# A change to a kernel

A Trainium2 kernel in raw Bass. Each change is traced through the code before it is run; then its result is given, and at the end why.

## The inputs

From the reference program:

~~~python
D_MODEL = 1024
BATCH = 1
SEQ = 512
DEPTH = 2
MEM_LEN = 256
EPS = 1e-6
NEG_INF = -1e30
FORCE_SCORE = 1e4
POOL_WIDTH = D_MODEL // 2
POOL_WINDOWS = (2, 4, 8, 16)
POOL_GROUPS = len(POOL_WINDOWS)
POOL_GROUP_DIM = POOL_WIDTH // POOL_GROUPS
DN_WIDTH = D_MODEL - POOL_WIDTH
DN_HEAD_DIM = 128
DN_HEADS = DN_WIDTH // DN_HEAD_DIM
DN_CONV = 4
DN_CHUNK = 64
A_SIZES = (POOL_WIDTH, DN_WIDTH, DN_WIDTH, DN_WIDTH, DN_WIDTH, DN_HEADS, DN_HEADS)
IN_A_COLS = POOL_WIDTH + 4 * DN_WIDTH + 2 * DN_HEADS
NSA_HEAD_DIM = 64
NSA_HEADS = D_MODEL // NSA_HEAD_DIM
NSA_GROUPS = 4
NSA_REP = NSA_HEADS // NSA_GROUPS
NSA_KV = NSA_GROUPS * NSA_HEAD_DIM
CMP_LEN = 32
CMP_STRIDE = 16
CMP_HIDDEN = 2 * NSA_HEAD_DIM
SLC_LEN = 64
SLC_TOP = 16
WINDOW = 512
NSA_QBLOCK = 32
C_SIZES = (D_MODEL, NSA_KV, NSA_KV, NSA_KV, NSA_KV, NSA_KV, NSA_KV, 3 * NSA_HEADS)
IN_C_COLS = D_MODEL + 6 * NSA_KV + 3 * NSA_HEADS
XA_HEADS = 4
XA_HEAD_DIM = D_MODEL // XA_HEADS
FF_DIM = 4 * D_MODEL
def setup_inputs(seed=0):
    out = dict(first_inputs(seed))
    for name, value in second_inputs(seed + 1).items():
        if name != "x":
            out[name + "_2"] = value
    return out
def setup_inputs(seed=0):
    import zlib
    import numpy as np
    out = dict(_drawn_inputs(seed))
    spreads = {}
    factors = {'c_pe_k': 8.0,
     'xa_ln': 8.0,
     'xa_mem_ln': 4.777,
     'a_q_gain_2': 8.0,
     'a_k_gain_2': 8.0,
     'a_sinks_2': 8.0,
     'b_conv_b_2': 8.0,
     'c_gamma_2': 8.0}
    for name, (base, spread) in spreads.items():
        noise = np.random.default_rng([zlib.crc32(name.encode()), seed]).standard_normal(out[name].shape)
        drawn = base * np.exp(spread * noise) if base else spread * noise
        out[name] = jnp.asarray(drawn.astype(out[name].dtype))
    for name, factor in factors.items():
        out[name] = (out[name] * factor).astype(out[name].dtype)
    return out
~~~

## The kernel

This version passes the check below. Parts that the changes do not touch are left out, as marked.

~~~python
from contextlib import ExitStack
import concourse.bass as bass
from concourse import mybir
F32 = mybir.dt.float32
U32 = mybir.dt.uint32
ALU = mybir.AluOpType
ACT = mybir.ActivationFunctionType
AX = mybir.AxisListType
P = 128
D = 1024
KB = D // P
T1 = 512
META = 16
T2 = T1 + META
MEM = 256
NTW = 256
# ... lines 17 to 69 left out
NORM = {}
def _norm(name, per, groups):
    global _b, _g
    before = list(NORM.values())[-1]["group0"] if NORM else 0
# ... lines 74 to 112 left out
def build(nc, x_dram, mem_in, meta_in, w_tiles, w_narrow, w_cmp, consts, pick_halves, params, out, stop=None):
    ctx = ExitStack()
    with ctx:
        def sb(name, shape, dt=F32):
            return ctx.enter_context(nc.sbuf_tensor(name, shape, dt))
        def sem(name):
            return ctx.enter_context(nc.semaphore(name))
        resid = sb("resid", [P, KB, T2])
        xn = sb("xn", [P, KB * T2])
        ring = [sb(f"ring{j}", [P, KB, NTW]) for j in range(2)]
        Z = sb("Z", [P, 32 * T2])
        AUX = sb("AUX", [P, 20 * T2])
        SCR = sb("SCR", [P, 12 * T2])
# ... lines 126 to 128 left out
        tiny = sb("tiny", [P, 288])
        PL = ctx.enter_context(nc.psum_tensor("PL", [P, 4, 512], F32))
        PX = ctx.enter_context(nc.psum_tensor("PX", [P, 4, 512], F32))
# ... lines 132 to 137 left out
        def blocks(buf, T, at=0, n=None):
            n = (buf.shape[1] // T - at) if n is None else n
            return buf[:, at * T:(at + n) * T].rearrange("p (b t) -> p b t", t=T)
        Z1, Z2 = blocks(Z, T1, 0, 32), blocks(Z, T2, 0, 32)
        X1, X2 = blocks(xn, T1, 0, 8), blocks(xn, T2, 0, 8)
        A1, A2 = blocks(AUX, T1, 0, 20), blocks(AUX, T2, 0, 20)
        S2 = blocks(SCR, T2, 0, 12)
        res1 = resid[:, :, META:T2]
        ident = K("ident")
        sq_buf, std_buf = S2[:, 4:8], S2[:, 8:10]
        acc_buf = S2[:, 0, :]
# ... lines 149 to 155 stand in the diff
        cmp_in = sem("cmp_in")
# ... lines 157 to 193 left out
        wq_sq, wq_sum, wq_root, wq_row, wq_vps, wq_v, wq_tab = (
# ... lines 195 to 203 stand in the diff
        conv_done, conv_act = sem("conv_done"), sem("conv_act")
# ... lines 205 to 224 left out
        N_S, N_BANK = 4, 3
        Sbuf = [SCR[:, 512 * j:512 * (j + 1)] for j in range(N_S)]
# ... lines 227 to 229 left out
        pt_bank = [PX[:, 3, :], PL[:, 1, :], PL[:, 3, :]]
# ... lines 231 to 243 left out
        padded_cmp = AUX[:, 8192:9344]
        gates = AUX[:, 9344:9536].rearrange("p (i g) -> p i g", i=4)
        gate_rows = AUX[:, 9536:10048]
        cPT = [AUX[0:64, 512 * j:512 * (j + 1)] for j in range(2)]
        cmp_m, cmp_s = tiny[:, 216:224], tiny[:, 224:232]
        NCMP = 31
        NSA = [("cmp", 0)]
        for _pr in range(8):
            for _a, _b in ((3, 0), (2, 1)):
                for _br in range(2):
                    NSA += [("job", _pr, _i, _e, _br) for _i in (_a, _b) for _e in range(2)]
# ... lines 255 to 267 stand in the diff
            g, blk, swp = pr // 2, (12, 16)[br], (14, 18)[br]
            return (blk if g % 2 == e else swp) + g // 2
        QUADS = ["xq0", "xo0", "f10", "f20", "c_out", "xq1", "xo1", "f11", "f21",
# ... lines 271 to 275 left out
        HEADS["c_out"] = [(0, 3), (3, 4)]
# ... lines 277 to 307 left out
        def quad_work(name):
            kind, h = quad_kind(name), LIN[name]["T"] // 2
            buf, at = {"Ain": (AUX, 8704), "Aout": (AUX, 6016), "B_in": (AUX, 6016), "B_out": (AUX, 8 * T2 + 5120),
# ... lines 311 to 369 left out
        def swap_of(b):
            return 0 if b >= 8 else 1 + b // 4
# ... lines 372 to 415 left out
        nm = [tiny[:, 249 + 8 * j:250 + 8 * j] for j in range(N_S)]
        sm = [tiny[:, 250 + 8 * j:251 + 8 * j] for j in range(N_S)]
        es = [tiny[:, 251 + 8 * j:252 + 8 * j] for j in range(N_S)]
        rc = [tiny[:, 252 + 8 * j:253 + 8 * j] for j in range(N_S)]
# ... lines 420 to 464 left out
        SH = [[SCR[:, 1552 + 256 * e + 128 * j:1680 + 256 * e + 128 * j] for j in range(2)] for e in range(2)]
# ... lines 466 to 478 left out
        HG_STATES = [t for t in HG_OUTPUTS if t[1] < NT2 - 1]
# ... lines 480 to 595 left out
        def _(sp):
            def load(n, j):
# ... lines 598 to 604 stand in the diff
                    sp.wait_ge(lin_done, 4 * i + 2 * j - 2)
                    load(2 * i + j, j)
            s, v = layer_done(len(LAYERS) - 1)
            for b in range(0, KB, 2):
                sp.wait_ge(s, v - 6 + b if s is psum_free else v)
                sp.dma_start(out[:, b:b + 2, :], res1[:, b:b + 2, :]).then_inc(out_sem, 16)
            sp.wait_ge(out_sem, 16 * KB // 2)
        @block.tensor
        def _(pe):
# ... lines 614 to 620 left out
            def norm(name, ready=()):
                src, dst, gain, inv, T = norm_spec(name)
                N = NORM[name]
                G = N["groups"]
# ... lines 625 to 639 left out
                if G == 1:
                    rows, lhs = P, lambda b: K("ones")
                if G > 1:
                    rows, lhs, pick = G, lambda b: K("sum_row", 7 - b // N["per"], 7 - b // N["per"] + G), K("pick")
# ... lines 644 to 739 left out
            def row_spread(name, g):
                N = NORM[name]
                G = N["groups"]
# ... lines 743 to 750 left out
            def attention(name):
# ... lines 752 to 761 left out
                def turn(n):
                    job, J = jobs[n], J0 + n
                    pe.wait_ge(sc_nrm, J + 1)
                    if J >= N_BANK:
                        pe.wait_ge(pt_sb, J - N_BANK + 1)
                    nq = job["nq"]
                    for c, (k0, kn, _) in enumerate(job["chunks"]):
                        mm = pe.transpose(pt_bank[J % N_BANK][0:kn, P * c:P * c + nq], Sbuf[J % N_S][0:nq, k0:k0 + kn],
                                          ident[0:nq, 0:nq])
                    mm.then_inc(pt_ps, 1)
                def values(n):
                    job, J = jobs[n], J0 + n
                    G = G0 + job["group"]
# ... lines 775 to 807 left out
                def turned(i):
                    blk, c = (8, 4)[i // 4], i % 4
                    if i >= 2:
                        pe.wait_ge(kv_sb, i - 1)
                    for h in range(H4):
                        mm = pe.transpose(PX[:, 1 + 2 * (i % 2), P * h:P * h + P], A1[:, blk + h, P * c:P * c + P], ident)
                    mm.then_inc(kv_ps, 1)
# ... lines 815 to 1015 left out
            def nsa():
# ... lines 1017 to 1060 left out
                for u in range(C_FIRST):
# ... lines 1062 to 1079 left out
                    if u >= 12:
# ... lines 1081 to 1095 stand in the diff
                    ps = sc_bank[n % 3]
                    if unit[-1] >= 3:
                        pe.wait_ge(na_max, unit[-1] - 2)
                    if NSA[n][0] == "cmp":
                        pr = NSA[n][1]
                        arrived(pr)
                        for i in range(4):
                            mm = pe.matmul(ps[:, 64 * i:64 * i + 64], Z1[:, pr, P * i:P * i + P],
                                           ck[:, pr // 2].rearrange("p e n -> p (e n)"), start=True, stop=True)
                        mm.then_inc(na_s, 1)
                        return
                    for n in unit:
                        _, pr, i, e, br = NSA[n]
# ... lines 1109 to 1123 stand in the diff
                        return
# ... lines 1125 to 1155 stand in the diff
                quadrants(n + "_in", prepared=n)
                L = LIN[n + "_z"]
                def gate_part(u, k0, k1):
# ... lines 1159 to 1162 left out
                    for k in range(k0, k1):
                        for c, a, e in halves(T2):
                            mm = pe.matmul(PL[:, 2 * h + c, 0:e - a], ring[t % 2][:, k, P * h:P * h + P], X2[:, k, a:e],
# ... lines 1166 to 1223 left out
                def turn(m):
                    nq, k0, k1 = w_span(m // 4)
                    if m:
                        pe.wait_ge(wa_pt, N_W * i + m)
                    for h in range(4):
                        if h % 2 == 0:
                            pe.wait_ge(*((wa_upper, N_W * i + m + 1) if h else (wa_nrm, inverted(i, m) + 1)))
                        for c, a in enumerate(range(k0, k1, P)):
                            kn = min(P, k1 - a)
                            mm = pe.transpose(PL[0:kn, c, nq * h:nq * h + nq], wS[m % N_WS][0:nq, h, P * c:P * c + kn],
                                              ident[0:nq, 0:nq])
                    mm.then_inc(wa_tps, 1)
                def values(m):
                    q_tile, g = m // 4, m % 4
                    nq, k0, k1 = w_span(q_tile)
                    pe.wait_ge(wa_pt, N_W * i + m + 1)
                    if m >= 2:
                        pe.wait_ge(wa_oc, N_W * i + m - 1)
                    for c, a in enumerate(range(k0, k1, P)):
                        kn = min(P, k1 - a)
                        pairs = wPT[m % 2][0:kn, c, 0:4 * nq].rearrange("p (x e t) -> p e x t", x=2, e=2)
                        for e in range(2):
                            mm = pe.matmul(PL[half(e), 2 + m % 2, 0:2 * nq].rearrange("p (x t) -> p x t", x=2),
                                           vdup[0:kn, a // P, g, 0:64], pairs[:, e], start=c == 0, stop=a + P >= k1)
                    mm.then_inc(wa_o, 1)
# ... lines 1249 to 1491 left out
        def _(act):
            own = [0]
            def step(ins):
                own[0] += 1
                ins.then_inc(act_step, 1)
                act.wait_ge(act_step, own[0])
# ... lines 1498 to 1509 left out
            def prepared_square(name, b):
                host, src, T = PREPARED_IN[name], norm_spec(name)[0], norm_spec(name)[-1]
# ... lines 1512 to 1518 stand in the diff
                        act.wait_ge(norm_sq_used, N["block0"])
# ... lines 1520 to 1526 stand in the diff
                    act.wait_ge(norm_sq_used, N["block0"] + b - 4)
                sq = sq_buf[:, (N["block0"] + b) % 4, 0:T] if b else acc_buf[:, 0:T]
                act.activation(sq, src[b], ACT.Square).then_inc(norm_sq, 1)
            def joined_squares(b):
# ... lines 1531 to 1536 left out
                for x in range(2):
# ... lines 1538 to 1541 left out
                    act.activation(sq, res1[:, b, :], ACT.Square,
                                   scale=Q("final_ln", b, b + 1) if x else 1.0).then_inc(norm_sq, 1)
            def final_root():
                N = NORM["final"]
                act.wait_ge(norm_sq_used, N["block0"] + 8)
                act.activation(factors("final"), PX[:, 1, :], ACT.Sqrt, scale=1.0 / D, bias=K("eps", 0, 1)).then_inc(norm_std, 1)
            def norm_root(name):
# ... lines 1549 to 1552 left out
                rows = P if N["groups"] == 1 else N["groups"]
# ... lines 1554 to 1568 left out
            def first_product(name, g):
# ... lines 1570 to 1573 left out
                act.activation(quad_work(name)[2 + n % 2], quad_bank(name, "m1"), ACT.Copy).then_inc(qd_c, 1)
# ... lines 1575 to 1594 left out
            def root(name):
                N, T = NORM[name], norm_spec(name)[-1]
                G = N["groups"]
# ... lines 1598 to 1603 left out
                def exps(n):
                    job, J = jobs[n], J0 + n
                    nq, b = job["nq"], J % N_S
                    act.wait_ge(sc_max, J + 1)
                    src, scale = sc_bank[J % N_BANK], job["scale"]
                    if J >= N_S:
                        act.wait_ge(pt_ps, J - N_S + 1)
                    act.activation(Sbuf[b][0:nq, 0:job["nk"]], src[0:nq, 0:job["nk"]], ACT.Exp, scale=scale,
                                   bias=nm[b][0:nq], accum_out=sm[b][0:nq]).then_inc(sc_exp, 1)
# ... lines 1613 to 1675 left out
                def turned(i):
                    c = i % 4
                    act.wait_ge(kv_ps, i + 1)
                    if i % 4 == 0:
                        act.wait_ge(norm_done, NORM["dn_qk"]["group0"] + (4 if i == 0 else 8))
                    for h in range(H4):
                        ins = act.activation((vtm, ktm)[i // 4][:, c, h, :], PX[:, 1 + 2 * (i % 2), P * h:P * h + P], ACT.Copy,
                                             scale=(beC, kdC)[i // 4][:, c, h:h + 1])
                    ins.then_inc(kv_sb, 1)
# ... lines 1685 to 1707 left out
            def memory(l, ready):
# ... lines 1709 to 1711 left out
                for j in range(2):
                    for q in range(2):
                        ps = t_step()
                        act.activation(xvt[:, j, 512 * q:512 * q + 512], ps, ACT.Copy).then_inc(t_sb, 1)
                attention(f"mem{l}")
                quadrants(f"xo{l}")
            def nsa(ready):
                norm("c", ready)
                for b in range(4):
# ... lines 1721 to 1730 left out
                    act.activation(strided[64:128, x, :, g + 1, :], every(Z1[64:128, 8 + b, :], 1), ACT.Copy).then_inc(t_sb, 1)
# ... lines 1732 to 1742 left out
                for n in range(8):
                    ps = t_step()
                    act.activation((vpad_s, vpad_w)[n // 4][:, n % 4, :, 64:128], ps[:, 0:256].rearrange("p (g c) -> p g c", g=4),
                                   ACT.Copy).then_inc(t_sb, 1)
# ... lines 1747 to 1752 left out
                    if n == 5:
                        ps = t_step()
                        for e in range(2):
                            r = slice(32 * e, 32 * e + 32)
                            ins = act.activation(cv[r, :, 64 * e:64 * e + 64], ps[r, 0:256].rearrange("p (g c) -> p g c", g=4),
                                                 ACT.Copy)
                        ins.then_inc(t_sb, 1)
                t_step()
                act.wait_ge(na_rows, 1)
                act.activation(gate_rows[0:48, :], gate_rows[0:48, :], ACT.Sigmoid).then_inc(t_sb, 1)
                for blk in (14, 18):
                    for b in range(2):
                        ps = t_step()
                        act.activation(Z1[:, blk + b, :], ps, ACT.Copy).then_inc(t_sb, 1)
                ps = t_step()
                step(act.activation(gates, ps[:, 0:192].rearrange("p (i g) -> p i g", i=4), ACT.Copy))
# ... lines 1769 to 1798 stand in the diff
                norm(n, ready)
# ... lines 1800 to 1807 left out
                act.activation(pair(qk_rows, T2), psb(PX[0:74], w_pair("sum", 0), T2), ACT.Sqrt, scale=1.0 / 64,
                               bias=K("eps", 0, 1)[0:74]).then_inc(wq_root, 1)
# ... lines 1810 to 1816 stand in the diff
                    d = vdup[:, 2 * x:2 * x + 2, :, :].rearrange("p k g c -> p (k g) c")
                    src = PX[:, at + x, :].rearrange("p (n c) -> p n c", c=64)
                    ins = act.activation(d[:, :, 0:64], src, ACT.Copy)
# ... lines 1820 to 1822 left out
                act.activation(vdup[0:META, 4, :, 0:64], src, ACT.Copy).then_inc(wq_v, 1)
# ... lines 1824 to 1829 left out
                for x in range(2):
                    for nq, t0, t1 in ((P, 0, 4), (META, 4, 5)):
                        rows = PX[0:nq, at, 74 * t0:74 * t1].rearrange("p (i r) -> p i r", r=74)[:, :, 64 * x:64 * x + 8]
# ... lines 1833 to 1837 left out
                for x in range(2):
                    act.wait_ge(wq_kn, 2 * i + x + 1)
                    act.dma_start(keyp[64:128, 2 * x, 1, :], Z2[0:64, 8 + x, :]).then_inc(key_half[x], 16)
                    act.dma_start(keyp[0:64, 2 * x + 1, 0, :], Z2[64:128, 8 + x, :]).then_inc(key_half[x], 16)
                    act.activation(keyp[0:64, 2 * x, 0, :], Z2[0:64, 8 + x, :], ACT.Copy)
                    act.activation(keyp[64:128, 2 * x + 1, 1, :], Z2[64:128, 8 + x, :], ACT.Copy).then_inc(wq_kd, 1)
                for u in range(3, 6):
                    open_gate(u)
                def exps(m):
                    nq, k0, k1 = w_span(m // 4)
                    j = m % N_WS
                    act.wait_ge(wa_sink, N_W * i + m + 1)
                    act.wait_ge(wa_max, N_W * i + m + 1)
                    for h in range(4):
                        S = wS[j][0:nq, h, 0:k1 - k0 + 1]
                        ins = act.activation(S, S, ACT.Exp, scale=-1.0, bias=w_nm[j][0:nq, h:h + 1],
                                             accum_out=w_sm[j][0:nq, h:h + 1])
                    ins.then_inc(wa_exp, 1)
                def turned(m):
                    nq, k0, k1 = w_span(m // 4)
                    act.wait_ge(wa_tps, N_W * i + m + 1)
                    if m >= 2:
                        act.wait_ge(wa_o, N_W * i + m - 1)
                    for c, a in enumerate(range(k0, k1, P)):
                        kn = min(P, k1 - a)
                        ins = act.activation(wPT[m % 2][0:kn, c, 0:4 * nq], PL[0:kn, c, 0:4 * nq], ACT.Copy)
                    ins.then_inc(wa_pt, 1)
# ... lines 1865 to 1946 left out
            def hgrn(ready):
# ... lines 1948 to 1956 left out
                for n, (j, q) in enumerate(CV_STEPS):
                    w = min(P, T2 - P * j)
                    act.wait_ge(vt_ps, 20 + n + 1)
                    act.activation(vt_c[0:w, j, 512 * q:512 * q + 512], PX[0:w, 2 + n % 2, :], ACT.Copy).then_inc(vt_sb, 1)
# ... lines 1961 to 1970 left out
                def output(h, c):
                    w = min(P, T2 - P * c)
                    m = HG_OUTPUTS.index((h, c))
                    act.wait_ge(hg_o, m + 1)
                    act.activation(Z2[:, h, P * c:P * c + w], PL[:, 1 + 2 * (m % 2), 0:w], ACT.Copy).then_inc(hg_osb, 1)
                def keys_turned(h):
                    act.wait_ge(hg_kt, h + 1)
                    act.activation(kTt[h % 2], PX[:, 2, :].rearrange("p (c t) -> p c t", c=4), ACT.Copy).then_inc(hg_ktsb, 1)
# ... lines 1979 to 1995 left out
                for m in range(30, 40):
                    output(*HG_OUTPUTS[m])
# ... lines 1998 to 2003 left out
                quadrants("C_out")
# ... lines 2005 to 2011 stand in the diff
            act.sem_inc(psum_free, 2)
            for k, layer in enumerate(LAYERS):
# ... lines 2014 to 2031 left out
        def _(dve):
# ... lines 2033 to 2036 left out
            def step(ins):
                counted(ins)
                dve.wait_ge(dve_step, own[0])
# ... lines 2040 to 2076 left out
            def norm(name):
                src, dst, gain, inv, T = norm_spec(name)
                N = NORM[name]
                rows = P if N["groups"] == 1 else N["groups"]
# ... lines 2081 to 2087 stand in the diff
                if N["groups"] == 1:
# ... lines 2089 to 2148 left out
            def weight_sums(name, t, part):
                L, w, (s1, s2, s4) = LIN[name], ring[t % 2], w_sum(name, t % 2)
                a11, a21, a12, a22 = (w[:, j::2, P * i:P * i + P] for j in range(2) for i in range(2))
                if part == 0:
                    dve.wait_ge(ring_in[t % 2], ((L["tile0"] + t) // 2 + 1) * 16)
                    dve.wait_ge(lin_done, 2 * (L["tile0"] + t) - 2)
                    counted(dve.tensor_tensor(s1, a21, a22, ALU.add))
                    counted(dve.tensor_tensor(a21, a11, a21, ALU.subtract))
                    dve.wait_ge(dve_step, own[0] - 1)
                    counted(dve.tensor_tensor(s2, s1, a11, ALU.subtract))
                else:
                    dve.wait_ge(dve_step, own[0])
                    dve.tensor_tensor(s4, a12, s2, ALU.subtract).then_inc(qd_s, 1)
# ... lines 2162 to 2286 left out
                    freed(dve.tensor_tensor(hi[:, low], hi[:, low] if kind == "add" else u_high, m["m4"], ALU.subtract))
# ... lines 2288 to 2291 left out
            def attention(name):
                jobs, J0, G0 = JOBS[name], job0[name], group0[name]
                def bias_max(n):
                    job, J = jobs[n], J0 + n
# ... lines 2296 to 2299 left out
                    dve.tensor_scalar(nm[b][0:nq], mx[b][0:nq], -job["scale"], None, ALU.mult).then_inc(sc_max, 1)
                def normalise(n):
                    job, J = jobs[n], J0 + n
                    nq, nk, b = job["nq"], job["nk"], J % N_S
                    dve.wait_ge(sc_exp, J + 1)
                    step(dve.reciprocal(rc[b][0:nq], sm[b][0:nq]))
                    S = Sbuf[b][0:nq, 0:nk]
                    dve.tensor_scalar(S, S, rc[b][0:nq], 1.0, ALU.mult, ALU.mult).then_inc(sc_nrm, 1)
                def output(n):
                    job, J = jobs[n], J0 + n
                    if not job["last"]:
                        return
                    G = G0 + job["group"]
                    dve.wait_ge(pv_done, J + 1)
                    for e, o in enumerate(job["outs"]):
                        ins = dve.tensor_copy(o, PL[:, 2 * (G % 2), P * e:P * e + job["nq"]])
                    ins.then_inc(o_done, 1)
# ... lines 2317 to 2332 left out
            def nsa():
                norm("c")
                at = per["delta"] + per["mem0"] + 16
                def projected(u, bank):
                    dve.wait_ge(lin_done, 2 * LIN["c_in"]["tile0"] + u + 1)
                    from_psum("c_in", Z1[:, C_ORDER[u], :], PL[:, bank, :])
                for u in range(C_FIRST):
                    projected(u, 2 * (u % 2))
                    if u == 12:
                        dve.wait_ge(t_ps, at + 1)
                        dve.tensor_tensor(gate_rows[0:48, :], PX[0:48, at % 4, :], factors("c")[0:48], ALU.mult).then_inc(na_rows, 1)
                dve.wait_ge(t_sb, per["delta"] + per["mem0"] + per["nsa"])
# ... lines 2345 to 2360 stand in the diff
                                                           groups(sc_bank[n % 3][:, 0:256])[:, :, e, :], ALU.mult, ALU.add)
                        step(ins)
                        step(dve.tensor_reduce(cmp_m, S.rearrange("p (i n) -> p i n", n=32), AX.X, ALU.max))
                        dve.tensor_tensor(S.rearrange("p (i n) -> p i n", n=32), S.rearrange("p (i n) -> p i n", n=32),
                                          cmp_m.rearrange("p (i n) -> p i n", n=1).broadcast_to([P, 8, 32]),
# ... lines 2366 to 2413 stand in the diff
                sums_tail("c_out", 0, (3, 4))
                quadrants("c_out")
            def delta():
# ... lines 2417 to 2449 left out
                for u in range(LIN["a_in"]["units"]):
# ... lines 2451 to 2465 left out
                    if u == 14:
                        rows = std_buf[0:8, 1, 0:T1]
                        dve.wait_ge(norm_std, rooted("dn_qk"))
                        dve.reciprocal(rows, rows).then_inc(norm_rows, 1)
# ... lines 2470 to 2548 left out
            def window(i):
# ... lines 2550 to 2552 left out
                def scaled_residual(t):
                    f, g = factors("final"), norm_spec("final")[2]
                    if t == 2:
                        dve.wait_ge(norm_std, rooted("final"))
                        dve.reciprocal(f, f).then_inc(norm_rows, 1)
# ... lines 2558 to 2570 left out
                if i == 0:
                    dve.tensor_scalar(nsink, Q("sinks"), -1.0, None, ALU.mult).then_inc(wa_nrm, 1)
# ... lines 2573 to 2579 stand in the diff
                    dve.tensor_tensor(Z2[:, b, :], Z2[:, b, :], tmp, ALU.add).then_inc(wq_rope, 1)
                dve.wait_ge(wq_root, i + 1)
                dve.reciprocal(qk_rows, qk_rows).then_inc(wq_row, 1)
# ... lines 2583 to 2615 left out
                def normalise(m):
                    nq, k0, k1 = w_span(m // 4)
                    j = m % N_WS
                    dve.wait_ge(wa_exp, N_W * i + m + 1)
                    dve.reciprocal(w_rc[j][0:nq], w_sm[j][0:nq]).then_inc(wa_nrm, 1)
                    dve.wait_ge(wa_nrm, inverted(i, m))
                    for h in range(2):
                        S = wS[j][0:nq, h, 0:k1 - k0]
                        ins = dve.tensor_scalar(S, S, w_rc[j][0:nq, h:h + 1], None, ALU.mult)
                    ins.then_inc(wa_nrm, 1)
# ... lines 2626 to 2827 left out
            def hgrn():
# ... lines 2829 to 2946 left out
                for u in range(5, 8):
                    copy_out("C_z", u)
                    if u == 5:
                        dve.wait_ge(norm_std, rooted("C_o"))
                        rows = std_buf[0:8, N["index"] % 2, 0:T]
                        dve.reciprocal(rows, rows).then_inc(norm_rows, 1)
# ... lines 2953 to 3003 left out
        def _(pool):
# ... lines 3005 to 3011 stand in the diff
                    s = 16 * i + 4 * (m % 4)
# ... lines 3013 to 3015 left out
                def normalise_upper(m):
# ... lines 3017 to 3019 left out
                    for h in range(2, 4):
                        S = wS[j][0:nq, h, 0:k1 - k0]
# ... lines 3022 to 3065 left out
            def norm_spread(name):
                i, T = SPREADS.index(name), norm_spec(name)[-1]
                rows = std_buf[0:8, NORM[name]["index"] % 2, 0:T]
                pool.wait_ge(norm_rows, rooted(name))
                pool.dma_start(norm_scratch[8 * i:8 * i + 8, 0:T], rows).then_inc(spread_out, 16)
# ... lines 3071 to 3085 left out
            if "nsa" in LAYERS:
                pool.wait_ge(psum_free, evacuated("f20"))
                pool.dma_start(w1, w_cmp).then_inc(cmp_in, 16)
                pool.wait_ge(psum_free, evacuated("f20") + 3)
                nc.gpsimd.memset(vpad_s, 0.0)
# ... lines 3091 to 3096 stand in the diff
            for i in range(2):
# ... lines 3098 to 3203 left out
~~~

## The check

Each version is built for the chip and then run in the instruction-level simulator with its race detector on. The run must end, and the outputs must be finite and agree with the reference within bounds. A version can fail by a data race, a semaphore race, a deadlock, NaN or inf, wrong values, a read of memory that it has not written, or a refusal by the build. The simulator fills memory that was never written with NaN and refuses most reads of bytes that still belong to an earlier tile.

## Change 1, to the kernel above

~~~diff
--- before.py
+++ after.py
@@ -149,7 +149,7 @@
         final_acc = std_buf[:, NORM["A0"]["index"] % 2, :]
         both_gains = tiny[:, 280:288]
         meta_sq = tiny[:, 0:8 * META].rearrange("p (b t) -> p b t", b=8)
-        x_in = [sem(f"x_in{j}") for j in range(4)]
+        act_in = [sem(f"act_in{j}") for j in range(4)]
         first_in, par_in, dn_rows = sem("first_in"), sem("par_in"), sem("dn_rows")
         io_in = sem("io_in")
         mem_sem = sem("mem_sem")
@@ -195,9 +195,9 @@
             sem(n) for n in ("wq_sq", "wq_sum", "wq_root", "wq_row", "wq_vps", "wq_v", "wq_tab"))
         wq_cos, wq_rope, wq_tps, wq_rs, wq_kbc, wq_kn, wq_kd, wq_z = (
             sem(n) for n in ("wq_cos", "wq_rope", "wq_tps", "wq_rs", "wq_kbc", "wq_kn", "wq_kd", "wq_z"))
-        swap_in, key_half = [sem(f"swap_in{j}") for j in range(3)], [sem(f"key_half{x}") for x in range(2)]
-        na_rows, na_s, na_max, na_exp, na_nrm, na_tps, na_pt, na_v, na_done = (
-            sem(n) for n in ("na_rows", "na_s", "na_max", "na_exp", "na_nrm", "na_tps", "na_pt", "na_v", "na_done"))
+        key_half = [sem(f"key_half{x}") for x in range(2)]
+        na_rows, na_s, na_max, na_exp, na_inv, na_cmp, na_nrm, na_pd, na_tps, na_pt, na_v, na_done = (
+            sem(n) for n in ("na_rows", "na_s", "na_max", "na_exp", "na_inv", "na_cmp", "na_nrm", "na_pd", "na_tps", "na_pt", "na_v", "na_done"))
         wa_s, wa_max, wa_exp, wa_nrm, wa_tps, wa_pt, wa_o, wa_oc, wa_out = (
             sem(n) for n in ("wa_s", "wa_max", "wa_exp", "wa_nrm", "wa_tps", "wa_pt", "wa_o", "wa_oc", "wa_out"))
         wa_sink, wa_upper = sem("wa_sink"), sem("wa_upper")
@@ -255,13 +255,30 @@
                 if _a == 3 and _pr < 7:
                     NSA.append(("cmp", _pr + 1))
         NSA_JOB = [sum(t[0] == "job" for t in NSA[:n]) for n in range(len(NSA))]
+        NSA_ENTRY = [n for n, t in enumerate(NSA) if t[0] == "job"]
         NSA_GROUPS = [(pr, i) for pr in range(8) for i in (3, 0, 2, 1)]
         NSA_UNITS = [(n,) if t[0] == "cmp" else (n, n + 1) for n, t in enumerate(NSA) if t[0] == "cmp" or t[3] == 0]
-        PTpair = [SCR[:, 512 * (N_S + j):512 * (N_S + j + 1)] for j in range(4)]
+        N_JS, N_PT = 8, 4
+        jobS = [buf[:, c:c + 512] for buf, a in ((SCR, 0), (SCR, 1024), (AUX, 1024), (SCR, 9 * T2)) for c in (a, a + 512)]
+        cmpS = [SCR[:, 9 * T2 + 1024 + 256 * j:9 * T2 + 1280 + 256 * j] for j in range(2)]
+        PTpair = [SCR[:, 2048 + 512 * j:2560 + 512 * j] for j in range(N_PT)]
+        job_nm, job_sm, job_rc = (tiny[:, 8 * x:8 * x + 8] for x in range(3))
         CMP_AT = [NSA.index(("cmp", pr)) for pr in range(8)]
         C_FIRST = 14
-        Q_SLOTS = list(range(8)) + [8 + 5 * j for j in range(16)]
-        Q_PART = {at: (C_FIRST + n // 4, n % 4) for n, at in enumerate(Q_SLOTS)}
+        Q_PART = {1 + 9 * n // 8: (C_FIRST + n // 8, n % 8) for n in range(48)}
+        def nsa_rows(n):
+            return cmpS[NSA[n][1] % 2] if NSA[n][0] == "cmp" else jobS[NSA_JOB[n] % N_JS]
+        def turned_by_dve(n):
+            return NSA[n][0] == "job" and NSA[n][3:] == (1, 0)
+        def nsa_bank(n):
+            return PL[:, 1, :] if NSA[n][0] == "job" and NSA[n][3] else PX[:, 3, :]
+        def nsa_copied(n):
+            who = turned_by_dve(n)
+            return na_pd if who else na_pt, sum(turned_by_dve(q) == who for q in range(n + 1))
+        def nsa_before(n):
+            upper = NSA[n][0] == "job" and NSA[n][3] == 1
+            same = [q for q in range(n) if (NSA[q][0] == "job" and NSA[q][3] == 1) == upper]
+            return same[-1] if same else None
         def nsa_group(pr, i):
             return NSA_GROUPS.index((pr, i))
         def nsa_keys(pr, e, br):
@@ -598,7 +615,7 @@
                 sp.dma_start(ring[j][:], w_tiles[bass.ds(n, 1)].rearrange("a p (k n) -> (a p) k n", k=KB)
                              ).then_inc(ring_in[j], 16)
             load(0, 0)
-            sp.wait_ge(x_in[3], 16)
+            sp.wait_ge(act_in[3], 16)
             load(1, 1)
             with sp.Fori(1, last_tile // 2) as i:
                 for j in range(2):
@@ -1081,15 +1098,14 @@
                         for b in range(2):
                             swapped((12, 16)[u - 12] + b)
                 gates_turned()
-                def query_quarter(u, part):
+                def query_part(u, k):
                     L, t = LIN["c_in"], u // 2
-                    if part == 0:
+                    if k == 0:
                         pe.wait_ge(ring_in[t % 2], ((L["tile0"] + t) // 2 + 1) * 16)
                         pe.wait_ge(psum_free, u0 + u + 2)
-                    for k in (2 * part, 2 * part + 1):
-                        mm = pe.matmul(PL[:, 3, :], ring[t % 2][:, k, P * (u % 2):P * (u % 2) + P], X1[:, k, :],
-                                       start=k == 0, stop=k == KB - 1)
-                    if part == 3:
+                    mm = pe.matmul(PL[:, 3, :], ring[t % 2][:, k, P * (u % 2):P * (u % 2) + P], X1[:, k, :],
+                                   start=k == 0, stop=k == KB - 1)
+                    if k == KB - 1:
                         mm.then_inc(lin_done, 1)
                 def scores(unit):
                     n = unit[0]
@@ -1109,15 +1125,17 @@
                         pe.matmul(sc_bank[n % 3][:, 0:P * (i + 1)], Z1[half(e), pr, P * i:P * i + P],
                                   Z1[half(e), nsa_keys(pr, e, br), 0:P * (i + 1)], start=True, stop=True).then_inc(na_s, 1)
                 def turn(n):
-                    pe.wait_ge(na_nrm, n + 1)
-                    if n >= 2:
-                        pe.wait_ge(na_pt, n - 1)
+                    S, bank = nsa_rows(n), nsa_bank(n)
+                    if nsa_before(n) is not None:
+                        pe.wait_ge(*nsa_copied(nsa_before(n)))
                     if NSA[n][0] == "cmp":
+                        pe.wait_ge(na_cmp, NSA[n][1] + 1)
                         for i in range(4):
-                            mm = pe.transpose(pt_bank[n % 2][0:64, P * i:P * i + P], Sbuf[n % N_S][:, 64 * i:64 * i + 64], ident)
+                            mm = pe.transpose(bank[0:64, P * i:P * i + P], S[:, 64 * i:64 * i + 64], ident)
                     else:
+                        pe.wait_ge(na_nrm, NSA_JOB[n] + 1)
                         for j in range(NSA[n][2] + 1):
-                            mm = pe.transpose(pt_bank[n % 2][:, P * j:P * j + P], Sbuf[n % N_S][:, P * j:P * j + P], ident)
+                            mm = pe.transpose(bank[:, P * j:P * j + P], S[:, P * j:P * j + P], ident)
                     mm.then_inc(na_tps, 1)
                 def values(unit):
                     if NSA[unit[0]][0] == "cmp":
@@ -1125,31 +1143,31 @@
                     _, pr, i, e, br = NSA[unit[0]]
                     g, G = pr // 2, nsa_group(pr, i)
                     o = PL[:, 2 * (G % 2), 0:P]
-                    pe.wait_ge(na_pt, unit[1] + 1)
+                    for n in unit:
+                        pe.wait_ge(*nsa_copied(n))
                     if br == 0:
                         if G >= 2:
                             pe.wait_ge(na_done, G - 1)
-                        pe.wait_ge(na_pt, CMP_AT[pr] + 1)
+                        pe.wait_ge(*nsa_copied(CMP_AT[pr]))
                         pe.matmul(o, cv[0:64, g, :], cPT[pr % 2][:, P * i:P * i + P], start=True, stop=False)
                     for j in range(i + 1):
                         for e, n in enumerate(unit):
                             mm = pe.matmul(o[half(e)], (vpad_s, vpad_w)[br][:, j, g, 64:128],
-                                           PTpair[NSA_JOB[n] % 4][:, P * j:P * j + P], start=False, stop=br == 1 and j == i)
+                                           PTpair[NSA_JOB[n] % N_PT][:, P * j:P * j + P], start=False, stop=br == 1 and j == i)
                     mm.then_inc(na_v, 2)
                 pe.wait_ge(t_sb, nt[0])
                 pe.wait_ge(psum_free, u0 + 2 + C_FIRST)
                 scores(NSA_UNITS[0])
-                for k in range(len(NSA_UNITS) + 2):
+                for k in range(len(NSA_UNITS) + 3):
+                    if 2 <= k < len(NSA_UNITS) + 2:
+                        for n in NSA_UNITS[k - 2]:
+                            turn(n)
                     if k + 1 < len(NSA_UNITS):
                         scores(NSA_UNITS[k + 1])
-                    for n in (NSA_UNITS[k] if k < len(NSA_UNITS) else ()):
-                        if n in Q_PART:
-                            query_quarter(*Q_PART[n])
-                    if 1 <= k <= len(NSA_UNITS):
-                        for n in NSA_UNITS[k - 1]:
-                            turn(n)
-                    if k >= 2:
-                        values(NSA_UNITS[k - 2])
+                    if k >= 3:
+                        values(NSA_UNITS[k - 3])
+                    if k in Q_PART:
+                        query_part(*Q_PART[k])
                 quadrants("c_out", [(na_done, 31)], source=(na_done, 0, 4))
             def window(i):
                 n = f"A{i}"
@@ -1512,7 +1530,7 @@
                 N = NORM[name]
                 if b == 0:
                     if name == "a":
-                        act.wait_ge(x_in[0], 16)
+                        act.wait_ge(act_in[0], 16)
                     else:
                         act.wait_ge(lin_done, 2 * LIN[host]["tile0"] + 1)
                     if N["block0"]:
@@ -1520,7 +1538,7 @@
                     if name[:3] == "mem":
                         act.wait_ge(mem_sem, 16 * (int(name[3]) + 1))
                 if name == "a":
-                    act.wait_ge(x_in[b // 2], 16)
+                    act.wait_ge(act_in[b // 2], 16)
                 elif name[:2] not in ("me", "xa"):
                     act.wait_ge(psum_free, evacuated(host) - 7 + b)
                 if b >= 5:
@@ -1769,30 +1787,33 @@
                 act.activation(gates[:, 0, 0:46:3], gates[:, 0, 0:46:3], ACT.Identity, scale=K("cmp_any", 0, 1)
                                ).then_inc(t_sb, 1)
                 def exps(n):
-                    S = Sbuf[n % N_S]
+                    S = nsa_rows(n)
                     act.wait_ge(na_max, n + 1)
                     if NSA[n][0] == "cmp":
-                        act.activation(S[:, 0:256], S[:, 0:256], ACT.Exp, scale=0.125).then_inc(na_exp, 1)
+                        act.activation(S, S, ACT.Exp, scale=0.125).then_inc(na_exp, 1)
                         return
-                    S = S[:, 0:P * (NSA[n][2] + 1)]
-                    act.activation(S, S, ACT.Exp, scale=-1.0, bias=nm[n % N_S], accum_out=sm[n % N_S]).then_inc(na_exp, 1)
+                    S, j = S[:, 0:P * (NSA[n][2] + 1)], NSA_JOB[n] % N_JS
+                    act.activation(S, S, ACT.Exp, scale=-1.0, bias=job_nm[:, j:j + 1], accum_out=job_sm[:, j:j + 1]).then_inc(na_exp, 1)
                 def turned(n):
                     act.wait_ge(na_tps, n + 1)
                     if NSA[n][0] == "cmp":
                         pr = NSA[n][1]
                         if pr >= 2:
                             act.wait_ge(na_v, 16 * (pr - 1))
-                        act.activation(cPT[pr % 2], pt_bank[n % 2][0:64, :], ACT.Copy).then_inc(na_pt, 1)
+                        act.activation(cPT[pr % 2], nsa_bank(n)[0:64, :], ACT.Copy).then_inc(na_pt, 1)
                         return
                     m, w = NSA_JOB[n], P * (NSA[n][2] + 1)
-                    if m >= 4:
-                        act.wait_ge(na_v, m - 3)
-                    act.activation(PTpair[m % 4][:, 0:w], pt_bank[n % 2][:, 0:w], ACT.Copy).then_inc(na_pt, 1)
-                for n in range(len(NSA) + 2):
-                    if n < len(NSA):
-                        exps(n)
-                    if n >= 2:
-                        turned(n - 2)
+                    if m >= N_PT:
+                        act.wait_ge(na_v, m - N_PT + 1)
+                    act.activation(PTpair[m % N_PT][:, 0:w], nsa_bank(n)[:, 0:w], ACT.Copy).then_inc(na_pt, 1)
+                for k in range(len(NSA_UNITS) + 2):
+                    late = [n for n in (NSA_UNITS[k - 2] if k >= 2 else ()) if not turned_by_dve(n)]
+                    early = NSA_UNITS[k] if k < len(NSA_UNITS) else ()
+                    for x in range(2):
+                        for n in early[x:x + 1]:
+                            exps(n)
+                        for n in late[x:x + 1]:
+                            turned(n)
                 quadrants("c_out")
             def window(i, ready):
                 n = f"A{i}"
@@ -1810,7 +1831,7 @@
                 for j, (rows, turned_rows) in enumerate(SWAPS):
                     for q in range(4):
                         to = 32 * (q + 1 - 2 * (q % 2))
-                        act.dma_start(turned_rows[to:to + 32], rows[32 * q:32 * q + 32]).then_inc(swap_in[j], 16)
+                        act.dma_start(turned_rows[to:to + 32], rows[32 * q:32 * q + 32]).then_inc(act_in[j], 16)
                 act.wait_ge(wq_vps, 2 * i + 1)
                 at = w_pair("v", 0)
                 for x in range(2):
@@ -2005,7 +2026,7 @@
             act.dma_start(cst[:, 0:N_FIRST], consts[:, 0:N_FIRST]).then_inc(first_in, 16)
             act.dma_start(par[:], params).then_inc(par_in, 16)
             for j in range(4):
-                act.dma_start(res1[:, 2 * j:2 * j + 2, :], x_dram[:, 2 * j:2 * j + 2, :]).then_inc(x_in[j], 16)
+                act.dma_start(res1[:, 2 * j:2 * j + 2, :], x_dram[:, 2 * j:2 * j + 2, :]).then_inc(act_in[j], 16)
             act.dma_start(cst[:, N_FIRST:N_CONST], consts[:, N_FIRST:N_CONST]).then_inc(io_in, 16)
             act.dma_start(nar[:], w_narrow).then_inc(io_in, 16)
             act.dma_start(resid[:, :, 0:META], meta_in).then_inc(io_in, 16)
@@ -2081,7 +2102,7 @@
                 rs = std_buf[0:rows, N["index"] % 2, 0:T]
                 if name == "a":
                     for b in range(8):
-                        dve.wait_ge(x_in[b // 2], 16)
+                        dve.wait_ge(act_in[b // 2], 16)
                         prepare(name, b)
                 dve.wait_ge(norm_std, rooted(name))
                 dve.reciprocal(rs, rs).then_inc(norm_rows, 1)
@@ -2345,16 +2366,16 @@
                 def groups(x):
                     return x.rearrange("p (i e n) -> p i e n", i=4, e=2)
                 def highest(n):
-                    S = Sbuf[n % N_S]
+                    S = nsa_rows(n)
                     if NSA[n][0] == "job" and NSA[n][2:] == (3, 0, 0):
                         for h in (2 * NSA[n][1], 2 * NSA[n][1] + 1):
                             ins = dve.tensor_scalar(head_tab[h % 4], K("causal_dist"), 8 * SLOPE[h], None, ALU.mult)
                         step(ins)
                     dve.wait_ge(na_s, n + 1)
-                    if n >= N_S:
-                        dve.wait_ge(na_tps, n - N_S + 1)
                     if NSA[n][0] == "cmp":
-                        S, pr = S[:, 0:256], NSA[n][1]
+                        pr = NSA[n][1]
+                        if pr >= 2:
+                            dve.wait_ge(na_tps, CMP_AT[pr - 2] + 1)
                         for e in range(2):
                             ins = dve.scalar_tensor_tensor(groups(S)[:, :, e, :],
                                                            K("cmp_dist").rearrange("p (i n) -> p i n", i=4), 8 * SLOPE[2 * pr + e],
@@ -2366,48 +2387,59 @@
                                           ALU.subtract).then_inc(na_max, 1)
                         return
                     _, pr, i, e, br = NSA[n]
-                    w = P * (i + 1)
+                    m, w = NSA_JOB[n], P * (i + 1)
+                    j = m % N_JS
+                    if m >= N_JS:
+                        dve.wait_ge(na_tps, NSA_ENTRY[m - N_JS] + 1)
                     dve.tensor_tensor_reduce(S[:, 0:w], head_tab[(2 * pr + e) % 4][:, 384 - P * i:512], sc_bank[n % 3][:, 0:w],
-                                             -0.125, 3e38, ALU.add, ALU.min, nm[n % N_S]).then_inc(na_max, 1)
-                def normalise(n):
-                    S = Sbuf[n % N_S]
+                                             -0.125, 3e38, ALU.add, ALU.min, job_nm[:, j:j + 1]).then_inc(na_max, 1)
+                def inverse_sums(unit):
+                    n = unit[-1]
                     dve.wait_ge(na_exp, n + 1)
                     if NSA[n][0] == "cmp":
                         h = 2 * NSA[n][1]
-                        S = S[:, 0:256].rearrange("p (i n) -> p i n", n=32)
+                        S = nsa_rows(n).rearrange("p (i n) -> p i n", n=32)
                         step(dve.tensor_reduce(cmp_s, S, AX.X, ALU.add))
                         step(dve.reciprocal(cmp_s, cmp_s))
                         c = cmp_s.rearrange("p (i e) -> p i e", e=2)
                         step(dve.tensor_tensor(c, c, gates[:, :, 3 * h:3 * h + 4:3], ALU.mult))
                         dve.tensor_tensor(S, S, cmp_s.rearrange("p (i n) -> p i n", n=1).broadcast_to([P, 8, 32]),
-                                          ALU.mult).then_inc(na_nrm, 1)
+                                          ALU.mult).then_inc(na_cmp, 1)
                         return
-                    _, pr, i, e, br = NSA[n]
-                    at = 3 * (2 * pr + e) + 1 + br
-                    step(dve.reciprocal(rc[n % N_S], sm[n % N_S]))
-                    S = S[:, 0:P * (i + 1)]
-                    dve.tensor_scalar(S, S, rc[n % N_S], gates[:, i, at:at + 1], ALU.mult, ALU.mult).then_inc(na_nrm, 1)
-                def output(n):
-                    if n >= len(NSA) or NSA[n][0] == "cmp" or NSA[n][3:] != (1, 1):
+                    j = NSA_JOB[unit[0]] % N_JS
+                    dve.reciprocal(job_rc[:, j:j + 2], job_sm[:, j:j + 2]).then_inc(na_inv, 1)
+                def turned(n):
+                    if not turned_by_dve(n):
+                        return
+                    m, w = NSA_JOB[n], P * (NSA[n][2] + 1)
+                    dve.wait_ge(na_tps, n + 1)
+                    if m >= N_PT:
+                        dve.wait_ge(na_v, m - N_PT + 1)
+                    dve.tensor_copy(PTpair[m % N_PT][:, 0:w], nsa_bank(n)[:, 0:w]).then_inc(na_pd, 1)
+                def output(unit):
+                    n = unit[-1]
+                    if NSA[n][0] == "cmp" or NSA[n][4] == 0:
                         return
                     _, pr, i, e, br = NSA[n]
                     dve.wait_ge(na_v, NSA_JOB[n] + 1)
                     dve.tensor_copy(A1[:, 4 + pr, P * i:P * i + P], PL[:, 2 * (nsa_group(pr, i) % 2), 0:P]).then_inc(na_done, 1)
-                for n in range(len(NSA) + 6):
-                    if n < len(NSA):
+                for k in range(len(NSA_UNITS) + 4):
+                    for n in (NSA_UNITS[k] if k < len(NSA_UNITS) else ()):
                         highest(n)
-                    if 1 <= n <= len(NSA):
-                        normalise(n - 1)
-                    if n in Q_PART and Q_PART[n][1] == 3:
-                        projected(Q_PART[n][0], 3)
-                    if n >= 6:
-                        output(n - 6)
-                    if n in (100, 101):
-                        weight_sums("c_out", 0, n - 100)
-                    if n == 120:
+                    if 1 <= k <= len(NSA_UNITS):
+                        inverse_sums(NSA_UNITS[k - 1])
+                    for n in (NSA_UNITS[k - 2] if 2 <= k < len(NSA_UNITS) + 2 else ()):
+                        turned(n)
+                    if k >= 4:
+                        output(NSA_UNITS[k - 4])
+                    if k - 1 in Q_PART and Q_PART[k - 1][1] == KB - 1:
+                        projected(Q_PART[k - 1][0], 3)
+                    if k in (58, 59):
+                        weight_sums("c_out", 0, k - 58)
+                    if k == 62:
                         dve.wait_ge(na_done, 24)
                         sums_head("c_out", 0, (0, 3))
-                    if n == 124:
+                    if k == 64:
                         sums_tail("c_out", 0, (0, 3))
                 dve.wait_ge(na_done, 32)
                 sums_head("c_out", 0, (3, 4))
@@ -2573,7 +2605,7 @@
                     dve.wait_ge(wa_nrm, 1)
                 def rope(r):
                     b, tmp = ROPED[r], S2[:, r % 2, :]
-                    dve.wait_ge(swap_in[swap_of(b)], 64 * (i + 1))
+                    dve.wait_ge(act_in[swap_of(b)], 64 * (i + 1) + 16)
                     gain = Q("k_gain_s" if b >= 8 else "q_gain_s", i, i + 1)
                     step(dve.scalar_tensor_tensor(tmp, swapped(b), gain, K("sin"), ALU.mult, ALU.mult))
                     dve.wait_ge(wq_cos, 10 * i + r + 1)
@@ -3005,7 +3037,7 @@
             def window(i):
                 pool.wait_ge(wq_tab, i + 1)
                 for r, b in enumerate(ROPED):
-                    pool.wait_ge(swap_in[swap_of(b)], 64 * (i + 1))
+                    pool.wait_ge(act_in[swap_of(b)], 64 * (i + 1) + 16)
                     pool.tensor_tensor(Z2[:, b, :], Z2[:, b, :], cos_k if b >= 8 else cos_q, ALU.mult).then_inc(wq_cos, 1)
                 def sink(m):
                     nq, k0, k1 = w_span(m // 4)
@@ -3091,6 +3123,12 @@
                 nc.gpsimd.memset(vpad_w, 0.0)
                 nc.gpsimd.memset(strided[:, :, :, 4, 2:32].rearrange("p x l n -> p (x l) n"), 0.0)
                 nc.gpsimd.memset(padded_cmp, 0.0).then_inc(pads, 1)
+                for n in NSA_ENTRY:
+                    _, pr, i, e, br = NSA[n]
+                    m, at = NSA_JOB[n], 3 * (2 * pr + e) + 1 + br
+                    S, j = nsa_rows(n)[:, 0:P * (i + 1)], m % N_JS
+                    pool.wait_ge(na_inv, m // 2 + 1)
+                    pool.tensor_scalar(S, S, job_rc[:, j:j + 1], gates[:, i, at:at + 1], ALU.mult, ALU.mult).then_inc(na_nrm, 1)
             if "mem1" in LAYERS:
                 pool.wait_ge(na_done, 32)
                 pool.dma_start(memx, mem_in).then_inc(mem_sem, 16)
~~~

### Trace

1. Inventory of the diff.
 - `x_in` and `swap_in` become `act_in[0..3]`. The two swap waits rise by 16.
 - Semaphores `na_inv`, `na_cmp` and `na_pd` are added. Removing three `swap_in` balances the count.
 - Buffers: `jobS` (8 x 512), `cmpS` (2 x 256), `PTpair`, and `job_nm/sm/rc` in `tiny[:, 0:24]`.
 - Helpers: `Q_PART` (one k per unit), `nsa_rows`, `nsa_bank`, `nsa_copied`, `nsa_before`.
 - PE: `query_part`, `turn`, `values`, and a pipeline one stage deeper.
 - ACT: `exps` and `turned` by unit.
 - DVE: `highest`, `inverse_sums`, `turned` for (e,br)=(1,0), `output`, and a new schedule.
 - Pool: a loop of 128 `tensor_scalar` normalisations.

2. `act_in`. `x_dram` loads give each index 16; each window's four swap DMAs give indices 0..2 another 64. Window 0 waits for 80 and window 1 for 144. Can a wait of 16 be met by a swap? The swaps are issued on the same ACT queue after ACT itself waited `act_in[b // 2], 16`, and their source rows come through all earlier layers. DVE's waits belong to norm "a", and SP waits on index 3, which no swap touches. The value 80 needs every increment. The Trainium skill's DMA page warns that two DMAs in flight sharing a semaphore can satisfy a partial count; here the x load has fully landed long before, and only the total is awaited. Closed.

3. Unit list. For pr=0: unit 0 is cmp0; 1..4 are (3,br0),(0,br0),(3,br1),(0,br1); 5 is cmp1; 6..9 are (2,br0),(1,br0),(2,br1),(1,br1). Each later pr<7 adds nine, and pr7 has units 64..71. That makes 72 units, 136 entries and 128 jobs.

4. Space. SCR is 12*528 = 6336 wide. `jobS` 0..3 take 0..2048 and `PTpair` takes 2048..4096. `jobS` 6,7 take 4752..5776; `cmpS` takes 5776..6288. `jobS` 4,5 are AUX 1024..2048, between `cPT` (0..1024) and outputs `A1[:, 4 + pr]` (2048 up). None of these overlap.
 `std_buf` is S2 blocks 8,9 = 4224..5280, so `jobS[6]` lies on `std_buf[:, 1]`. Does that hit `factors("c")`, still read by `projected` until k=54? It depends on the parity of `NORM["c"]["index"]`, which is left out. Starting at exactly 9*T2 leaves `std_buf[:, 0]` untouched, which fits an even index but does not prove it. `tiny[:, 0:24]` lies under `meta_sq`; its writers are left out, as are the places of `head_tab` and the c_out sums. These stay unresolved.

5. Score banks. `scores` waits `na_max >= unit[-1] - 2`: for unit (n,n+1), entries through n-2 are evacuated, and entry n+1 reuses the bank of n-2. At k=0 `scores((1,2))` skips the wait with three fresh banks. Closed.

6. `jobS` reuse. Job m waits `na_tps >= NSA_ENTRY[m-8]+1`. That transpose followed `na_nrm`, which followed `na_inv`, `na_exp` and `na_max`. So the old DVE, ACT, Pool and PE accesses to slot j, `job_nm`, `job_sm` and `job_rc` are all complete. `job_rc[j:j+2]` writes two columns, and both `highest` calls of the unit waited for both old jobs. `cmpS` waits on `CMP_AT[pr-2]` likewise. Closed.

7. Normalisation. DVE increments `na_inv` once per job unit; Pool waits `m // 2 + 1`, so jobs 0,1 wait for 1 and jobs 126,127 for 64. DVE waited `na_exp` through the unit's last entry, covering both sums and both exps. `gates` was finished under the `t_sb` total that DVE waited for, so Pool is ordered through `na_inv`. All operands are in SBUF, and both pointer scalars are columns of fp32 buffers; PSUM is not touched. The Pool loop follows the pads and precedes the mem1 load, which waits `na_done` 32 anyway. Closed.

8. Turns and copies. Cmp and e=0 use PX bank 3; e=1 uses PL bank 1. `turn` waits for the copy of the preceding entry in the same bank: `na_pt` counted over ACT copies, `na_pd` over DVE copies. Each semaphore has one incrementing engine, in entry order. For unit 3's e=1, job 5 has br=1 and its predecessor is unit 2's e=1 entry, copied by DVE; `nsa_copied` then names `na_pd` with 2. Correct.
 Slot reuse: m=4 waits `na_v >= 1`, met at 2 after jobs 0,1; m=5 waits 2, the same unit. At m=127, 124 is reached after jobs 122,123. `cPT[pr % 2]` waits 16*(pr-1), all jobs of pr-2. `values` waits for both entries of the unit and for the cmp copy. Closed.

9. Accumulation. Groups (pr,3) and (pr,0) lie in PL banks 0 and 2 while open together. `start=True` occurs once per group over 128 partitions; later matmuls add. Group G waits `na_done >= G-1` before clearing the bank. The query accumulates in PL bank 3 alone, so its split into eight pieces meets no other clear. Score, transpose and output banks stay disjoint, assuming `sc_bank` is PX 0..2, whose line is left out.

10. Does the new pipeline cycle? PE trip k: `turn(k-2)`, `scores(k+1)`, `values(k-3)`, query. `turn(k-2)` needs `inverse_sums(k-2)`, in DVE trip k-1 ahead of its `turned(k-3)`, which needs only PE trip k-1. It also needs copies of unit k-3, made in trip k-1 of ACT or DVE. `scores(k+1)` needs `highest` in DVE trip k at most, ahead of DVE's `turned(k-2)`. DVE `output(k-4)` needs `values` of PE trip k-1. ACT trip k needs `turn(k-2)` of PE trip k, which never needs ACT trip k. A copy in trip k needs `values` two job units back, at latest unit k-4, in PE trip k-1. Around cmp unit 5: `values(4)` at k=7, `turn(6)` at k=8, and `values(6)` at k=9 needs `output(3)` from DVE trip 7. At the ends, PE runs to k=74, ACT to 73 and DVE to 75, so unit 71 is drained everywhere. No cycle.

11. Queries. `Q_PART` keys are 1..8, 10..17, and so on to 53, without collisions. Unit 14 finishes at k=8, DVE projects at k=9, and unit 15 starts at k=10 after `psum_free`. pr2 is needed by cmp2, scored at k=13. pr7 is projected at k=54 and needed at k=58. The weight sums at k=58 come after the last query.

12. Output sums. k=62 waits `na_done` 24; pr5 ends at unit 54, whose output is DVE trip 58, so the wait is already met. The final head waits 32 after all outputs. Closed.

13. Weighing. No printed wait is missing or circular, and the sums, gates and shapes carry the same arithmetic as before. The riskiest new access is `jobS[6]` over `std_buf[:, 1]`; its closing fact is unseen, and the block offset 9*T2 suggests that the live row is the other one. Within printed lines the slot reuse closes at `dve.wait_ge(na_tps, NSA_ENTRY[m - N_JS] + 1)`. The forecast is a pass, with the remaining doubt on hidden aliasing in SCR, AUX and `tiny`.

Verdict before the run: it passes the check (chance of passing: 77 in 100).

### Result

The version passed the check.

## Why change 1 passed

A near version failed with a data race:

~~~text
RaceCondition: Single-core race (core 0)
WRITE(AUX) without proper synchronization with prior op WRITE(AUX) which is DVE instruction #1039, but this WRITE is only synchronized with DVE instructions through #1034.
Prior Instruction I-17645 : DVE TensorCopy wait:S[na_v]>=8 out=[dt.float32@AUX_set+2048:[[10560, 128], [1, 128]]] in=[dt.float32@PL_set+1024:[[2048, 128], [1, 128]]]  update:S[na_done]++1
[cut]
~~~

From that version to this one:

~~~diff
--- before.py
+++ after.py
@@ -259,8 +259,8 @@
         NSA_GROUPS = [(pr, i) for pr in range(8) for i in (3, 0, 2, 1)]
         NSA_UNITS = [(n,) if t[0] == "cmp" else (n, n + 1) for n, t in enumerate(NSA) if t[0] == "cmp" or t[3] == 0]
-        N_JS, N_PT = 8, 6
-        jobS = [SCR[:, 512 * j:512 * (j + 1)] for j in range(4)] + [AUX[:, 1024 + 512 * j:1536 + 512 * j] for j in range(4)]
-        cmpS = [AUX[:, 3072 + 256 * j:3328 + 256 * j] for j in range(2)]
-        PTpair = [SCR[:, 2048 + 512 * j:2560 + 512 * j] for j in range(4)] + [AUX[:, 3584 + 512 * j:4096 + 512 * j] for j in range(2)]
+        N_JS, N_PT = 8, 4
+        jobS = [buf[:, c:c + 512] for buf, a in ((SCR, 0), (SCR, 1024), (AUX, 1024), (SCR, 9 * T2)) for c in (a, a + 512)]
+        cmpS = [SCR[:, 9 * T2 + 1024 + 256 * j:9 * T2 + 1280 + 256 * j] for j in range(2)]
+        PTpair = [SCR[:, 2048 + 512 * j:2560 + 512 * j] for j in range(N_PT)]
         job_nm, job_sm, job_rc = (tiny[:, 8 * x:8 * x + 8] for x in range(3))
         CMP_AT = [NSA.index(("cmp", pr)) for pr in range(8)]
~~~

The easiest break is the storage placement in AUX, because the finished heads go there through `A1[:, 4 + pr, P * i:P * i + P]`. These columns start at 2048 for `pr` 0 and step by 512, up to 6144.

The line that keeps it right is the new `jobS`: only slots 4 and 5 lie in AUX, at columns 1024 to 2048, ending where the outputs begin. Slots 6 and 7 and `cmpS` went to SCR from `9 * T2`, and `PTpair` has four slots, all in SCR.

In the near version slot 6 was AUX 2048 to 2560, the output block of `pr` 0. Its prior write fits exactly: offset 2048, source PL at 1024 (bank 2), `na_v` at 8, hence job 7, the output for `pr` 0, `i` 0. The racing write is cut from the message. It is likely `highest` for job 14, which takes slot 6, covers 256 columns and waits for scores and an old transpose, not for that copy.

Ordering alone would not have saved it, since the finished output would still be overwritten. That version's values were not run to the end. The rule comes from the code's column ranges and the message: an output kept for later may not share bytes with a recycled slot. The Trainium skill adds that a same-engine queue on VectorE is no visibility fence.

On a chip. No chip run of this version is shown, and a pass in the simulator leaves that open.

The trace in hindsight. Step 4 decided it: "`jobS` 4,5 are AUX 1024..2048, between `cPT` (0..1024) and outputs". Recounted, the first output column is 4 * 512 = 2048, so the boundary is exact.

Step 4's doubts about `std_buf[:, 1]`, `tiny`, `head_tab` and the c_out sums rested on left-out lines, and step 9 assumed `sc_bank`. The pass settles these for the simulator only. Step 13 ranked the `std_buf` overlap as riskiest, while the near run broke at the AUX outputs.

To carry over. When a change adds recycled slots inside a large shared buffer, compute each slot's column range and compare it with outputs that accumulate there until a later layer reads them, even when the same engine writes both.
